# A change to a kernel

A Trainium2 kernel in raw Bass. Each change is traced through the code before it is run; then its result is given, and at the end why.

## The inputs

From the reference program:

~~~python
D_MODEL = 1024
BATCH = 1
SEQ = 512
DEPTH = 2
RW_HEADS = 8
RW_HEAD_DIM = 64
RW_WIDTH = RW_HEADS * RW_HEAD_DIM
RW_DECAY_RANK = 64
RW_ICLR_RANK = 64
RW_GATE_RANK = 128
RW_COLS = 3 * RW_WIDTH + RW_DECAY_RANK + RW_ICLR_RANK + RW_GATE_RANK
RW_GN_EPS = 64e-5
RET_HEADS = 4
RET_QK_DIM = 64
RET_V_DIM = 128
RET_QK_WIDTH = RET_HEADS * RET_QK_DIM
RET_V_WIDTH = RET_HEADS * RET_V_DIM
RET_COLS = 2 * RET_QK_WIDTH + 2 * RET_V_WIDTH
RET_CHUNK = 128
ROPE_BASE = 10000.0
SG_GROUPS = 4
SG_CHUNK = 128
SG_WIDTH = 512
SG_GROUP_DIM = SG_WIDTH // SG_GROUPS
SG_COLS = 2 * SG_WIDTH
N_BRANCH = 3
BRANCH_WIDTH = 512
GATE_COLS = N_BRANCH * D_MODEL
IN_COLS = RW_COLS + RET_COLS + SG_COLS + GATE_COLS
D_FF = 2816
CONV_WIDTH = 3
EPS = 1e-6
N_HEADS = 4
HEAD_DIM = 64
BR_WIDTH = N_HEADS * HEAD_DIM
N_BRANCH_2 = 5
N_MEM = 256
ROPE_THETA = 10000.0
Q_BLOCK = 128
DSA_TOPK_MAX = 256
IDX_HEADS = 4
IDX_DIM = 32
KV_LATENT = 128
NSA_KV_DIM = 64
CMP_LEN = 32
CMP_STRIDE = 16
def setup_inputs(seed=0):
    out = dict(first_inputs(seed))
    for name, value in second_inputs(seed + 1).items():
        if name != "x":
            out[name + "_2"] = value
    return out
def setup_inputs(seed=0):
    import zlib
    import numpy as np
    out = dict(_drawn_inputs(seed))
    spreads = {}
    factors = {'rw_w_up': 8.0,
     'rw_a0': 4.8,
     'rw_k_k': 4.971,
     'rw_k_a': 4.233,
     'rw_lnx_g': 4.426,
     'rw_lnx_b': 8.0,
     'sg_ln_g': 5.07,
     'sg_ln_b': 8.0,
     'ffn_conv_b': 3.88,
     'norm_g_2': 3.821,
     'kv_norm_2': 8.0,
     'nsa_pe_k_2': 8.0,
     'nsa_pe_v_2': 3.962,
     'nsa_wc1_k_2': 2.726,
     'nsa_wc2_k_2': 2.73,
     'mem_norm_2': 8.0,
     'final_norm_2': 2.788}
    for name, (base, spread) in spreads.items():
        noise = np.random.default_rng([zlib.crc32(name.encode()), seed]).standard_normal(out[name].shape)
        drawn = base * np.exp(spread * noise) if base else spread * noise
        out[name] = jnp.asarray(drawn.astype(out[name].dtype))
    for name, factor in factors.items():
        out[name] = (out[name] * factor).astype(out[name].dtype)
    return out
~~~

## The kernel

This version passes the check below. Parts that the changes do not touch are left out, as marked.

~~~python
from contextlib import ExitStack, contextmanager
import numpy as np
import concourse.bass as bass
import concourse.mybir as mybir
F32 = mybir.dt.float32
F32R = mybir.dt.float32r
I32 = mybir.dt.int32
ALU = mybir.AluOpType
ACT = mybir.ActivationFunctionType
AX = mybir.AxisListType
P = 128
T = 512
D = 1024
# ... lines 14 to 16 left out
NCH = T // CH
# ... lines 18 to 21 left out
RW_TILES, RET_TILES, SG_TILES = 14, 12, 8
# ... lines 23 to 27 left out
    at, out = 0, {}
# ... lines 29 to 37 left out
RCH = 64
NRC = T // RCH
# ... lines 40 to 43 left out
def constants1():
# ... lines 45 to 55 left out
    level = [(i >> (l + 1) == j >> (l + 1)) & ((i >> l) % 2 == 0) & ((j >> l) % 2 == 1) for l in range(6)]
# ... lines 57 to 61 left out
def constants1b():
# ... lines 63 to 69 left out
    inv = np.float32(1.0) / np.power(np.float32(10000.0), np.linspace(0, 1, 32, dtype=np.float32))
# ... lines 71 to 83 left out
    half = width // 2
# ... lines 85 to 95 left out
        self.engine, self.sem, self.n = engine, sem, 0
# ... lines 97 to 106 left out
        self.stack, self.used, self.count = ExitStack(), [], 0
ENDED = Semaphores()
@contextmanager
def phase(nc, *names, landed=()):
    stack, side = ExitStack(), "ab"[ENDED.count % 2]
    ENDED.count += 1
    sems = {name: stack.enter_context(nc.semaphore(f"{name}_{side}")) for name in names if not (landed and name in LANDED)}
# ... lines 114 to 120 left out
    ENDED.stack, ENDED.used = stack, list(sems.values())
# ... lines 122 to 128 left out
def stream(sp, sems, core, unit, count, blocks=KD, ring=RING, freed="split", ahead=False):
# ... lines 130 to 142 left out
def high_part(act, sems, core, s, half):
    width = s[1]
    act.copy(core.wh[:, half, 0:width], slot(core, s[0], s[1])[:, 0:width]).then_inc(sems["rounded"], 1)
def low_part(dve, sems, core, s, half):
    width = s[1]
# ... lines 148 to 154 left out
def three_passes(pe, bank, core, half, h_ready=None):
# ... lines 156 to 158 left out
        mm = block_passes(pe, bank, core, half, k, core.hh[:, k, :], core.hl[:, k, :], k == 0, k == KD - 1)
# ... lines 160 to 164 left out
def project(pe, sems, core, count, h_ready=None):
# ... lines 166 to 208 left out
def spread_root(pe, sems, core, first=0, bank=7):
    for c in range(NCH):
        mm = pe.matmul(core.banks[bank][:, c * CH:(c + 1) * CH], core.by_token[:, first + c:first + c + 1].to_broadcast([P, P]),
                       core.eye[:, :], start=True, stop=True)
# ... lines 213 to 236 left out
def norm_scale(dve, sems, own, x, root, gain, out, tiles=KD):
# ... lines 238 to 249 left out
def norm_high(act, sems, core, tmp, k):
    act.wait_ge(sems["raw"], k + 1)
    act.copy(core.hh[:, k, :], tmp[:, k % 4, :]).then_inc(sems["h_rounded"], 1)
# ... lines 253 to 260 left out
A_TILE = RW_TILES
GROUPS = T // P
LEVELS = 5
# ... lines 264 to 276 left out
def sequel(g, l, half):
    pieces = [(piece, c) for c in (2 * g - 2, 2 * g - 1) for piece in ("mix", "u", "ys")]
    n = 2 * (l - 1) + half
    return pieces[n] if g and n < len(pieces) else None
def rwkv(nc, core, layer, b, units, loads, y, landed):
    par, small, con, banks = core.par, core.small, core.con, core.banks
    x_flat = core.x[:, :, :].rearrange("p a t -> p (a t)")
    p, rate, gate, bonus, tok, staging = b["p_rw"], b["C"], b["D"], b["F"], b["tok"], b["staging"]
    decay, lw = b["B"], p[:, A_TILE:A_TILE + 4, :]
# ... lines 286 to 289 left out
    def col(name, n):
        return par[:, PAR1[name] + n:PAR1[name] + n + 1]
    one_less_ka, one_less_mu = core.tiny[:, 0:4], core.tiny[:, 4:18]
    mid, end, factor = core.tiny[:, 32:64], core.tiny[:, 64:96], core.tiny[:, 96:128]
    def by_chunk(t):
# ... lines 295 to 304 stand in the diff
        return ap.rearrange("p (j n) -> p j n", j=8)
# ... lines 306 to 312 stand in the diff
    inv, state = eight(b_flat[:, 0:T]), four(b_flat[:, 3 * T:3 * T + 256])
    inv_t = [eight(b_flat[:, (1 + s) * T:(2 + s) * T]) for s in range(2)]
    spare = 4 * KD * P
    xs = eight(core.ring[:, spare:spare + T])
    level_t = [eight(core.ring[:, spare + (1 + s) * T:spare + (2 + s) * T]) for s in range(2)]
    mix, u_out = (four(core.ring[:, spare + 3 * T + n * 256:spare + 3 * T + (n + 1) * 256]) for n in range(2))
    count = IN1_TILES
    u_high, u_low = b["u_high"], b["u_low"]
    gain, norm_tmp = par[:, PAR1["norm1"]:PAR1["norm1"] + 8], b["norm_tmp"]
# ... lines 322 to 328 stand in the diff
            def load(s):
                tile = RW_ORDER[s] if s < RW_TILES else s
                sp.dma_start(slot(core, s % RING, KD * P), units(tile)).then_inc(sems[LANDED[s % RING]], 16)
            def spill(s):
# ... lines 333 to 335 left out
            for dst, src in loads:
                sp.dma_start(dst, src).then_inc(sems["params"], 16)
# ... lines 338 to 348 left out
        def _(pe):
# ... lines 350 to 365 left out
            def fill(name):
                for n in range(taken[0], min(taken[0] + blocks[name], KD * (count - RW_TILES))):
                    tile_block(RW_TILES + n // KD, n % KD)
                taken[0] += blocks[name]
# ... lines 370 to 397 left out
            fill(("tail", 0))
            pe.wait_ge(sems["rkk"], 1)
            for m in range(4):
                product(16 + m, head, tmp[:, m, :])
            fill(("tail", 1))
# ... lines 403 to 502 stand in the diff
                    pe.wait_ge(sems["level_ready"], n)
                    if l == 1:
# ... lines 505 to 519 stand in the diff
                for piece in ("mix", "u", "ys"):
                    recur((piece, c))
                    fill((piece, c))
        @block.scalar
        def _(act):
# ... lines 525 to 527 left out
            def step(s):
# ... lines 529 to 532 left out
                if s < RW_TILES:
# ... lines 534 to 536 left out
                    act.mul(p[:, tile, :], banks[s % 2][:, :], one_less_mu[:, tile:tile + 1]).then_inc(sems["evacuated"], 1)
                else:
                    if s >= RW_TILES + 2:
                        act.wait_ge(sems[f"spilled{s % 2}"], 16 * ((s - RW_TILES) // 2))
                    act.copy(staging[:, s % 2, :], banks[s % 2][:, :]).then_inc(sems["evacuated"], 1)
# ... lines 542 to 554 left out
            for s in range(RW_TILES):
# ... lines 556 to 570 left out
                if s == 6:
# ... lines 572 to 577 left out
                    for m in range(4):
                        act.activation(grow[:, m, :], k[:, m, :], ACT.Square, scale=col("k_k", m)).then_inc(sems["keys_squared"], 1)
                if s == 7:
                    for m in range(4):
                        act.mul(kk[:, m, :], k[:, m, :], col("k_k", m)).then_inc(sems["scaled_keys"], 1)
# ... lines 583 to 585 left out
                if s == 10:
                    act.wait_ge(sems["exponents"], 1)
                    act.activation(lw, lw, ACT.Exp, scale=-DECAY_RATE).then_inc(sems["before_exp"], 1)
# ... lines 589 to 598 left out
                steps(("tail", n))
            def recur(piece):
                if piece is None:
                    return
# ... lines 603 to 623 stand in the diff
                    steps(("inv", g, l))
            for c in (NRC - 2, NRC - 1):
                for piece in ("mix", "u", "ys"):
                    recur((piece, c))
                    steps((piece, c))
        @block.gpsimd
        def _(pool):
            for g in range(GROUPS):
                pool.wait_ge(sems["masked"], 5 * g + 5)
                for l in range(1, LEVELS + 1):
                    n = LEVELS * g + l - 1
                    if n >= 2:
                        pool.wait_ge(sems["x_mm"], n - 1)
                    pool.tensor_tensor(level_t[n % 2], neg_nt(g % 2), small_mask("level", l), ALU.mult).then_inc(sems["level_ready"], 1)
        @block.vector
        def _(dve):
            own = Own(dve, sems["own"])
# ... lines 641 to 649 left out
            for s in range(RW_TILES):
# ... lines 651 to 660 left out
                dve.scalar_tensor_tensor(out=p[:, tile, 1:], in0=banks[s % 2][:, 0:T - 1], scalar=col("mu", tile), in1=p[:, tile, 1:],
                                         op0=ALU.mult, op1=ALU.add).then_inc(sems["mixed"], 1)
# ... lines 663 to 711 left out
            own(dve.tensor_tensor(rate[:, :, :], rate[:, :, :], kk, ALU.mult))
# ... lines 713 to 718 left out
            own(dve.tensor_tensor(lw, lw, kk, ALU.mult))
            own.settle()
            dve.wait_ge(sems["grown"], 2)
            own(dve.tensor_tensor(rate[:, :, :], rate[:, :, :], grow, ALU.mult))
# ... lines 723 to 725 left out
            own.settle()
            own(dve.memset(state, 0.0))
            own.settle()
# ... lines 729 to 764 stand in the diff
                lows(("pair", g))
                dve.wait_ge(sems["init"], 2 * g + 2)
                for l in range(1, LEVELS + 1):
# ... lines 768 to 770 left out
                    else:
                        lows(("inv", g, l - 1))
                    if l < LEVELS:
# ... lines 774 to 784 stand in the diff
            for c in (NRC - 2, NRC - 1):
# ... lines 786 to 792 stand in the diff
def slots_of(slots, count):
    blocks, done, total = dict(slots), {}, 0
    for name, n in slots:
# ... lines 796 to 799 left out
class Extra:
    def __init__(self, unit, first, count, slots, banks, staging):
        self.unit, self.first, self.count, self.banks, self.staging = unit, first, count, banks, staging
# ... lines 803 to 806 left out
def extra_load(sp, sems, core, e, t):
    sp.dma_start(slot(core, t % RING, KD * P), e.unit(e.first + t)).then_inc(sems[LANDED[t % RING]], 16)
# ... lines 809 to 811 left out
def load_merge(sp, core, n, slot_w, width, src):
    sp.dma_start(core.ring[:, n * slot_w:n * slot_w + width], src).then_inc(core.landed[2][n], 16)
def extra_transfers(sp, sems, core, e, begun=False):
    def spill(t):
        if t >= 0:
            sp.wait_ge(sems["evacuated"], t + 1)
            sp.dma_start(core.g_spill[e.first + t], e.staging[t % 2]).then_inc(sems[SPILLED[t % 2]], 16)
# ... lines 819 to 826 left out
    for half in range(2):
# ... lines 828 to 835 left out
        mm = block_passes(pe, e.bank(t)[:, :], core, t % 2, k, core.hh[:, k, :], core.hl[:, k, :], k == 0, k == KD - 1)
# ... lines 837 to 845 left out
def extra_evacuations(act, sems, core, e, name):
    while e.act_at < e.done.get(name, 0):
# ... lines 848 to 851 left out
        act.copy(e.staging[t % 2], e.bank(t)[:, :]).then_inc(sems["evacuated"], 1)
# ... lines 853 to 865 left out
def branches(nc, core, b, y_rw, y, y_sg, e, first_gates):
    con, banks, ident, par, small = core.con_b, core.banks, core.ident, core.par, core.small_b
# ... lines 868 to 873 left out
    def table(name, n):
        return con[:, CONST1B[name]:CONST1B[name] + n]
    def par_at(name, m):
        return par[:, PAR1[name] + m:PAR1[name] + m + 1]
    with phase(nc, *EXTRA, "tables", "qk_landed", "v_landed", "sv_landed", "su_landed", "g_landed", "small_landed", "mean_mm",
# ... lines 879 to 881 left out
               "masked", "mix_mm", "rw_done") as (block, sems):
# ... lines 883 to 898 left out
        def _(pe):
            def fill(n):
                extra_products(pe, sems, core, e, n)
# ... lines 902 to 964 left out
                    pe.wait_ge(sems["y_out"], 2 * c)
# ... lines 966 to 986 left out
            pe.wait_ge(sems["y_out"], 2 * NCH)
# ... lines 988 to 997 left out
            pe.wait_ge(sems["masked"], 1)
# ... lines 999 to 1007 left out
                mm.then_inc(sems["mix_mm"], 1)
# ... lines 1009 to 1027 left out
                act.copy(b["vt"][:, c, :], banks[(5, 7)[c % 2]][:, :]).then_inc(sems["v_out"], 1)
# ... lines 1029 to 1039 left out
                    act.copy(y[:, half::2, c * CH:(c + 1) * CH], wide(banks[(1, 7)[half]][:, 0:256], 2)).then_inc(sems["y_out"], 1)
# ... lines 1041 to 1056 left out
                act.copy(b["vt"][:, c, :], banks[(1, 7)[c % 2]][:, :]).then_inc(sems["sg_t_out"], 1)
            taken("turned")
        @block.vector
        def _(dve):
            own = Own(dve, sems["own"])
            scale = 64 ** -0.5
            def rotate(i):
                src = (q if i < 2 else k)[:, i % 2, :]
# ... lines 1065 to 1100 left out
                dve.tensor_tensor(wide(b["kt"][:, c, :], 4), wide(banks[c % 2][:, 0:256], 4), kdec, ALU.mult).then_inc(sems["k_out"], 1)
# ... lines 1102 to 1114 left out
            own.tell(sems["masked"])
# ... lines 1116 to 1134 left out
            dve.wait_ge(sems["y_out"], 2 * NCH)
# ... lines 1136 to 1152 left out
                dve.wait_ge(sems["mix_mm"], m + 1)
                own(dve.tensor_tensor(y_sg[:, m, :], sg_u[:, m, :], banks[sum_banks[m]][:, :], ALU.mult))
            own.settle()
def merge(nc, core, layer, gates, branch, out_units, ys, highs, lows, blocks, merged, gate, part, following, stored, reload, loads=()):
    n_br = len(ys)
    kept = stored.shape[2]
    own = n_br - kept
    per = own + 1
    count = KD * per
    banks, x = core.banks, core.x
# ... lines 1163 to 1166 left out
    with nc.sbuf_tensor(f"squares{core.count}", [P, 3, T], F32) as core.squares, \
# ... lines 1168 to 1170 left out
        def width(n):
            return branch_w if n < count and n % per == own else wide_w
        def place(n):
            at = (n % RING) * slot_w
            return core.ring[:, at:at + width(n)]
# ... lines 1176 to 1330 left out
def ffn(nc, core, up_units, down_units, conv, high, low, landed, following, loads, rope=None, final=None):
    par, banks, x = core.par, core.banks, core.x
# ... lines 1333 to 1336 left out
    with nc.sbuf_tensor(f"squares{core.count}", [P, 3, T], F32) as core.squares, \
# ... lines 1338 to 1342 left out
        def place(n):
            at = (n % RING) * width(n)
            return core.ring[:, at:at + width(n)]
# ... lines 1346 to 1432 left out
            own = Own(dve, sems["own"])
# ... lines 1434 to 1500 left out
def split_weights(nc, core, blocks=KD):
    core.count = core.count + 1
    with nc.sbuf_tensor(f"weights_high{core.count}", [P, 2, blocks * P], F32R) as core.wh, \
            nc.sbuf_tensor(f"weights_low{core.count}", [P, 2, blocks * P], F32R) as core.wl:
# ... lines 1505 to 1507 left out
        def buf(stack, name, shape, dt=F32):
            return stack.enter_context(nc.sbuf_tensor(f"{name}{layer}", [P] + shape, dt))
        core.hh, core.hl = buf(outer, "h_high1", [KD, T], F32R), buf(outer, "h_low1", [KD, T], F32R)
# ... lines 1511 to 1513 left out
        core.con = buf(outer, "con1_sb", [NCONST1])
# ... lines 1515 to 1549 left out
        one, other = core.landed[0:2]
# ... lines 1551 to 1635 left out
    at = np.arange(896)[None, :] - 384
# ... lines 1637 to 1640 left out
    tok = np.arange(4)[None, :, None] * P + i[:, :, None]
# ... lines 1642 to 1645 left out
    inv = np.stack([10000.0 ** (-np.float32(2.0) * (np.arange(P) % (w // 2)).astype(np.float32) / np.float32(w))
                    * np.where(np.arange(P) % w < w // 2, -1, 1) for w in (64, 32)], 1)
# ... lines 1648 to 1655 left out
        self.positions, self.inv = placed("positions_sb", [T], I32, 12)[:, :], placed("inverse_sb", [2], F32, 13)[:, :]
        self.loads = ((self.positions, positions.to_broadcast([P, T])), (self.inv, w["con2"][:, CONST2["inv"]:CONST2["inv"] + 2]))
def rope_vector(dve, sems, own, r, m):
    turn = 2 * np.pi
# ... lines 1660 to 1680 left out
        own(dve.scalar_tensor_tensor(out=a, in0=t, scalar=-(high, middle, low)[m - 6], in1=a, op0=ALU.mult, op1=ALU.add))
# ... lines 1682 to 1704 left out
        self.gain, self.next_gain, self.both = gain, next_gain, both
# ... lines 1706 to 1730 left out
    first, both, mean = (core.by_token[:, n * NCH:(n + 1) * NCH] for n in (1, 0, 2))
# ... lines 1732 to 1745 left out
def project2(nc, core, units, b, p, gain, tmp, u_high, u_low, loads, landed, last_gain=None):
    con, small, par, banks, tables = b["con"], core.small, core.par, core.banks, b["tables"]
# ... lines 1748 to 1758 left out
    x_flat = core.x[:, :, :].rearrange("p a t -> p (a t)")
# ... lines 1760 to 1762 left out
    turn, mem_tmp = tmp[:, 0:2, :], tmp[:, 2:4, :].rearrange("p a (c n) -> p (a c) n", c=2)
# ... lines 1764 to 1792 left out
                    sp.wait_ge(sems["turned"], r - 1)
# ... lines 1794 to 1814 left out
                    sp.wait_ge(sems["turned"], 2)
# ... lines 1816 to 2055 left out
            own = Own(dve, sems["own"])
# ... lines 2057 to 2073 left out
                    own.tell(sems["turned"])
# ... lines 2075 to 2126 left out
def attention(nc, core, b, pairs, forgotten, e, first_gates):
    banks, ident = core.banks, core.ident2
    stats, probs, turned, score = b["stats"], b["probs"], b["probsT"], b["score"]
# ... lines 2130 to 2143 left out
    def half(h):
        return slice(64 * h, 64 * h + 64)
    with phase(nc, *EXTRA, "cum_mm", "cum_out", "logit_mm", "masked", "exped", "inverted", "ready", "scaled", "t_mm", "t_out", "pv_mm",
               "y_out", "own", "ranked", "replaced") as (block, sems):
# ... lines 2148 to 2159 left out
                    pe.wait_ge(sems["masked"], s - 1)
# ... lines 2161 to 2186 left out
                    pe.wait_ge(sems["y_out"], done)
# ... lines 2188 to 2212 left out
                act.wait_ge(sems["masked"], s + 1)
# ... lines 2214 to 2246 left out
        def _(dve):
            own = Own(dve, sems["own"])
            def mask(s):
                if not has(s):
                    return
                if s == 0:
                    dve.wait_ge(sems["cum_out"], NH)
                if s >= 3:
                    dve.wait_ge(sems["t_mm"], 2 * s - 4)
                dve.wait_ge(sems["logit_mm"], s + 1)
                w = width(s)
                for h in range(2):
                    own(dve.tensor_tensor_reduce(out=probs[s % 3][:, h, 0:w], in0=banks[2 * (s % 2) + h][:, 0:w],
                                                 in1=pair(s)["mask"](h, steps[s][1]), scale=1.0, scalar=NEG * 1e-5, op0=ALU.add,
                                                 op1=ALU.max, accum_out=stats[:, s % 3, h:h + 1]))
                own.settle()
                dve.tensor_scalar(stats[:, s % 3, 2:4], stats[:, s % 3, 0:2], -SCALE, None, ALU.mult).then_inc(sems["masked"], 1)
# ... lines 2264 to 2306 left out
            dve.wait_ge(sems["y_out"], len(finished))
def stick_breaking(nc, core, b, p, e):
    con, banks = b["con"], core.banks
    tl = TILES2
    width = [T - j * P for j in range(4)]
    at = [sum(width[:j]) for j in range(5)]
# ... lines 2313 to 2323 left out
        at = 384 if j == 3 else 0
# ... lines 2325 to 2355 left out
                    extra_products(pe, sems, core, e, ("first", h))
# ... lines 2357 to 2370 left out
                    pe.wait_ge(sems["y_out"], h)
# ... lines 2372 to 2413 left out
            own = Own(dve, sems["own"])
# ... lines 2415 to 2461 left out
                                  ALU.mult).then_inc(sems["y_out"], 1)
            dve.wait_ge(sems["y_out"], 4)
class TwoBuffers:
    def __init__(self, queries, others):
        self.queries, self.others = queries, others
    def __getitem__(self, at):
        rows, tiles, tokens = at
# ... lines 2469 to 2473 left out
def block2_layer(nc, core, layer, w, con, tables):
    with ExitStack() as outer:
        def buf(stack, name, shape, dt=F32, rows=P):
            return stack.enter_context(nc.sbuf_tensor(f"{name}{layer}", [rows] + shape, dt))
        tl = TILES2
        queries = buf(outer, "queries", [Q_TILES, T])
        core.hh, core.hl = buf(outer, "h_high3", [KD, T], F32R), buf(outer, "h_low3", [KD, T], F32R)
# ... lines 2481 to 2484 left out
        others = buf(inner, "others", [STORED2 - Q_TILES, T])
# ... lines 2486 to 2493 left out
        with split_weights(nc, core), nc.sbuf_tensor(f"norm_tmp3{layer}", [P, 4, T], F32) as tmp:
# ... lines 2495 to 2504 left out
        x_flat = core.x[:, :, :].rearrange("p a t -> p (a t)")
        beside_stick = 5
        with ExitStack() as stack:
            b["cum"], b["stats"] = buf(stack, "cum", [2, T]), buf(stack, "stats", [3, 6])
            with ExitStack() as scratch:
# ... lines 2510 to 2517 left out
                with nc.sbuf_tensor(f"rel{layer}", [P, 4, T], F32) as b["rel"], nc.sbuf_tensor(f"stick_low{layer}", [P, 2, KD * P], F32R) as core.wl:
# ... lines 2519 to 2531 left out
                def pair(name, m, k, values, mask, keys=grow, triangle=None, row=None, first=True, last=True):
# ... lines 2533 to 2536 left out
                pairs = []
# ... lines 2538 to 2568 left out
        with split_weights(nc, core, 2 * N_BR2), nc.sbuf_tensor(f"y_high2{layer}", [P, 10, T], F32R) as y_high, \
                nc.sbuf_tensor(f"y_low2{layer}", [P, 10, T], F32R) as y_low, nc.sbuf_tensor(f"part2{layer}", [P, 2, T], F32) as part, \
                nc.sbuf_tensor(f"stored2{layer}", [P, 2, N_STORED, T], F32) as stored:
            ys, highs, lows = ([a[:, 2 * n:2 * n + 2, :] for n in range(N_BR2)] for a in (queries, y_high, y_low))
            merge(nc, core, layer, gates, lambda d: w["branch2"][layer * KD + d], lambda d: w["out2"][layer * KD + d], ys, highs, lows, 2,
                  merged, gate, part, following, stored, ((core.x[:, :, :], core.x_spill),), loads)
def layout2(i):
    w = i["w_in_2"]
    at, c = 0, {}
# ... lines 2578 to 2590 left out
    def rows(v, k):
# ... lines 2592 to 2608 left out
def program(nc, w, positions, out):
    core = Core()
    ENDED.stack, ENDED.used, ENDED.count = ExitStack(), [], 0
    core.x_spill = nc.dram_tensor("x_spill", (P, KD, T), F32, kind="Internal").ap()
    core.g_spill = nc.dram_tensor("g_spill", (KD * N_STORED, P, T), F32, kind="Internal").ap()
    core.t_spill = nc.dram_tensor("t_spill", (P, 4, T), F32, kind="Internal").ap()
    core.p_spill = nc.dram_tensor("p_spill", (RET_TILES + SG_TILES, P, T), F32, kind="Internal").ap()
    with ExitStack() as stack:
        def buf(ctx, name, shape):
            return ctx.enter_context(nc.sbuf_tensor(name, [P] + shape, F32))
        core.x, core.ring = buf(stack, "x", [KD, T]), buf(stack, "ring", [RING_COLUMNS])
        core.slots = core.ring
        core.count = 0
# ... lines 2622 to 2628 stand in the diff
        core.eye, core.by_token = buf(stack, "eye", [P]), buf(stack, "by_token", [3 * NCH + 1])
        with ExitStack() as ctx:
            core.par = buf(ctx, "par1_sb", [NPAR1])
            with nc.sbuf_tensor("squares0", [P, 3, T], F32) as core.squares, \
                    phase(nc, "x0", "x1", "x2", "x3", "loaded", "filled", *ROOT) as (block, sems):
                @block.sync
                def _(sp):
                    for n in range(4):
                        sp.dma_start(core.x[:, 2 * n:2 * n + 2, :], w["x"][:, 2 * n:2 * n + 2, :]).then_inc(sems[f"x{n}"], 16)
                    loads = ((core.par[:, 0:NPAR1], w["par1"][0]), (core.eye[:, :], w["con1"][:, CONST1["ident"]:CONST1["ident"] + P]),
                             (gains[:, :], w["gains"]))
                    for dst, src in loads:
                        sp.dma_start(dst, src).then_inc(sems["loaded"], 16)
# ... lines 2642 to 2697 left out
~~~

## The check

Each version is built for the chip and then run in the instruction-level simulator with its race detector on. The run must end, and the outputs must be finite and agree with the reference within bounds. A version can fail by a data race, a semaphore race, a deadlock, NaN or inf, wrong values, a read of memory that it has not written, or a refusal by the build. The simulator fills memory that was never written with NaN and refuses most reads of bytes that still belong to an earlier tile. The race detector takes semaphore waits and drains, with what follows from them, as order. Queue order serves between TensorE's matmuls and transposes, except in the row-tile case below; on another engine it does not order a compute instruction's write after an earlier compute instruction's read, whatever the distance. It also counts as data races, when nothing orders them, two engines on one PSUM bank and 32-partition quadrant, reads included; two matmuls from different row tiles of one tiling mode into one bank and quadrant; and two Pool instructions in which different Q7 cores both read or both write the same 16 partitions, the cores being counted from each operand's start partition. A wait on an engine's compute instruction covers its earlier compute instructions. Most reads of SBUF or PSUM bytes last written under another tensor's name are refused, padding included.

## Change 1, to the kernel above

~~~diff
--- before.py
+++ after.py
@@ -295,10 +295,24 @@
         return t.rearrange("p (m c) -> p m c", m=4)
     def table(name, n):
         return con[:, CONST1[name]:CONST1[name] + n]
-    def nq(s, cc):
-        return x_flat[:, (2 * s + cc) * T:(2 * s + cc + 1) * T].rearrange("p (m n) -> p m n", m=4)
-    def pq(s, cc):
-        return x_flat[:, (4 + 2 * s + cc) * T:(5 + 2 * s + cc) * T].rearrange("p (m n) -> p m n", m=4)
+    def item(cc, m):
+        return 4 * (m // 2) + 2 * cc + m % 2
+    def eight_pairs(at):
+        return x_flat[:, at * T:(at + 2) * T].rearrange("p (j n) -> p j n", j=8)
+    def nq(s):
+        return eight_pairs(2 * s)
+    def pq(s):
+        return eight_pairs(4 + 2 * s)
+    def of_chunk(ap, cc):
+        return ap.rearrange("p (k c i) n -> p k c i n", k=2, c=2)[:, :, cc, :, :]
+    def half(h):
+        return slice(64 * h, 64 * h + 64)
+    def token_half(h, m):
+        return half(h if m < 2 else 1 - h)
+    def both_banks(n, at, width):
+        return core.bank_pairs[n][:, :].rearrange("p (k f) -> p k f", k=2)[:, :, at:at + width]
+    def in_pairs(ap, n):
+        return ap.rearrange("p k (i n) -> p k i n", n=n)
     def neg_nt(s):
         return x_flat[:, 2 * s * T:(2 * s + 2) * T].rearrange("p (j n) -> p j n", j=8)[:, :, RCH:P]
     def eight(ap):
@@ -306,7 +320,7 @@
     def four(ap):
         return ap.rearrange("p (m n) -> p m n", m=4)
     def mask(name):
-        return table(name, P).rearrange("p (o n) -> p o n", o=1).to_broadcast([P, 4, P])
+        return table(name, P).rearrange("p (o q n) -> p o q n", o=1, q=1).to_broadcast([P, 2, 2, P])
     def small_mask(name, l=0):
         at = CONST1[name] + l * RCH
         return con[:, at:at + RCH].rearrange("p (o n) -> p o n", o=1).to_broadcast([P, 8, RCH])
@@ -322,7 +336,7 @@
     with phase(nc, *LANDED, "projected", "evacuated", "scaled", "mixed", "rounded", "split", *NORM, *OPENING, "params", "x_spilled",
                "spilled0", "spilled1", "less_ready", "hidden", "prep_mm", "prep_out", "key_factor", "keys_squared", "scaled_keys", "exponents",
                "before_exp", "grown", "rkk", "ready", "tok_mm", "tok_out", "pair_mm", "masked", "init", "level_ready", "x_mm", "x_out",
-               "inv_mm", "inv_out", "invT_mm", "invT_out", "mix_mm", "mix_out", "u_mm", "u_out", "ys_mm", "s_ready", "y_out",
+               "inv_mm", "inv_out", "invT_mm", "invT_out", "mix_mm", "mix_out", "u_mm", "u_out", "ys_mm", "s_ready", "y_out", "y_half",
                "own", "own_act", landed=landed) as (block, sems):
         @block.sync
         def _(sp):
@@ -403,100 +417,142 @@
             fill(("tail", 2))
             pe.wait_ge(sems["ready"], 1)
             ident = table("ident64", RCH)
-            def half(h):
-                return slice(64 * h, 64 * h + 64)
-            def turn(g, i, bank, src):
+            kinds = [(i, k) for i in range(2) for k in range(2)]
+            def turn(g, n, at, src):
                 for cc in range(2):
                     t = slice((2 * g + cc) * RCH, (2 * g + cc + 1) * RCH)
-                    for m in range(4):
-                        at = cc * 256 + m * 64
+                    for i, k in kinds:
+                        col, m = at + (2 * cc + i) * 64, 2 * k + i
                         for h in range(2):
-                            mm = pe.matmul(bank[half(h), at:at + 64], src[half(h), m, t], ident[half(h), :], start=True, stop=True)
-                mm.then_inc(sems["tok_mm"], 1)
-            def pairs(g, cc, bank, left):
+                            mm = pe.matmul(banks[2 * n + k][token_half(h, m), col:col + 64], src[half(h), m, t], ident[half(h), :],
+                                           start=True, stop=True)
+                return mm
+            def pairs(g, cc, n):
                 t = slice((2 * g + cc) * RCH, (2 * g + cc + 1) * RCH)
-                for m in range(4):
-                    for h in range(2):
-                        both = p[half(h), m:A_TILE + m + 1:A_TILE, t]
-                        mm = pe.matmul(bank[half(h), m * P:(m + 1) * P].rearrange("p (q n) -> p q n", q=2), left[half(h), m, t], both,
-                                       start=True, stop=True)
+                for q, left in enumerate((rate, k)):
+                    for i, kind in kinds:
+                        m = 2 * kind + i
+                        for h in range(2):
+                            both = p[half(h), m:A_TILE + m + 1:A_TILE, t]
+                            out = banks[2 * n + kind][token_half(h, m), 256 * q + i * P:256 * q + (i + 1) * P]
+                            mm = pe.matmul(out.rearrange("p (q n) -> p q n", q=2), left[half(h), m, t], both, start=True, stop=True)
                 mm.then_inc(sems["pair_mm"], 1)
             def transposed_pairs(g):
                 for cc in range(2):
                     t = slice((2 * g + cc) * RCH, (2 * g + cc + 1) * RCH)
-                    for m in range(4):
-                        at = cc * 256 + m * 64
+                    for i, kind in kinds:
+                        col, m = (2 * cc + i) * 64, 2 * kind + i
                         for h in range(2):
-                            mm = pe.matmul(banks[4][half(h), at:at + 64], lw[half(h), m, t], rate[half(h), m, t], start=True, stop=True)
+                            mm = pe.matmul(banks[4 + kind][token_half(h, m), col:col + 64], lw[half(h), m, t], rate[half(h), m, t],
+                                           start=True, stop=True)
                 mm.then_inc(sems["pair_mm"], 1)
-            def levels(bank, left, right, name):
+            items = [(j, kind) for j in range(4) for kind in range(2)]
+            def level_x(left):
+                for j, kind in items:
+                    for h in range(2):
+                        at = token_half(h, 2 * kind)
+                        mm = pe.matmul(banks[4 + kind][half(h), j * 64:(j + 1) * 64], left[at, 4 * kind + j, :], inv[at, 4 * kind + j, :],
+                                       start=True, stop=True)
+                mm.then_inc(sems["x_mm"], 1)
+            def level_inv(s):
+                for j, kind in items:
+                    for h in range(2):
+                        at = token_half(h, 2 * kind)
+                        mm = pe.matmul(banks[4 + kind][at, 256 + j * 64:256 + (j + 1) * 64], inv_t[s][half(h), 4 * kind + j, :],
+                                       xs[half(h), 4 * kind + j, :], start=True, stop=True)
+                mm.then_inc(sems["inv_mm"], 1)
+            def level_inv_t(s):
                 for j in range(8):
                     for h in range(2):
-                        mm = pe.matmul(bank[half(h), j * 64:(j + 1) * 64], left[half(h), j, :], right[half(h), j, :], start=True, stop=True)
-                mm.then_inc(sems[name], 1)
+                        mm = pe.matmul(banks[2][half(h), j * 64:(j + 1) * 64], xs[half(h), j, :], inv_t[s][half(h), j, :],
+                                       start=True, stop=True)
+                mm.then_inc(sems["invT_mm"], 1)
             def recur(piece):
                 if piece is None:
                     return
                 what, c = piece
                 g, cc = c // 2, c % 2
                 s, t = g % 2, slice(c * RCH, (c + 1) * RCH)
-                kt, vt, bt = (tok[:, s, i, :].rearrange("p (j n) -> p j n", j=8)[:, 4 * cc:4 * cc + 4, :] for i in (1, 0, 2))
-                bank = banks[7]
+                kt, vt, bt = (eight(tok[:, s, i, :]) for i in (1, 0, 2))
+                first, second = banks[6], banks[7]
+                def place(bank, at, h, m, lhsT, rhs, start, stop):
+                    return pe.matmul(bank[half(h), at:at + 64], lhsT, rhs, start=start, stop=stop)
                 if what == "mix":
                     pe.wait_ge(sems["s_ready"], c + 1)
                     pe.wait_ge(sems["masked"], 5 * g + 5)
                     if c:
-                        pe.wait_ge(sems["y_out"], c)
-                    for m in range(4):
+                        pe.wait_ge(sems["y_out"], 2 * c)
+                    for i in range(2):
                         for h in range(2):
-                            pe.matmul(bank[half(h), m * 64:(m + 1) * 64], lw[half(h), m, t], state[half(h), m, :], start=True, stop=False)
+                            pe.matmul(first[half(h), i * 64:(i + 1) * 64], lw[half(h), i, t], state[half(h), i, :], start=True, stop=False)
                         for h in range(2):
-                            mm = pe.matmul(bank[half(h), m * 64:(m + 1) * 64], pq(s, cc)[half(h), m, RCH:P], vt[half(h), m, :],
-                                           start=False, stop=True)
+                            at, j = half(1 - h), item(cc, 2 + i)
+                            pe.matmul(second[half(h), P + i * 64:P + (i + 1) * 64], pq(s)[at, j, RCH:P], vt[at, j, :],
+                                      start=True, stop=True)
+                        for h in range(2):
+                            j = item(cc, i)
+                            pe.matmul(first[half(h), i * 64:(i + 1) * 64], pq(s)[half(h), j, RCH:P], vt[half(h), j, :],
+                                      start=False, stop=True)
+                    for i in range(2):
+                        for h in range(2):
+                            mm = pe.matmul(first[half(h), P + i * 64:P + (i + 1) * 64], lw[half(h), 2 + i, t], state[half(h), 2 + i, :],
+                                           start=True, stop=True)
                     mm.then_inc(sems["mix_mm"], 1)
                 if what == "u":
-                    pe.wait_ge(sems["mix_out"], c + 1)
+                    pe.wait_ge(sems["mix_out"], 2 * c + 2)
                     pe.wait_ge(sems["invT_out"], LEVELS * (g + 1))
-                    for m in range(4):
+                    for i, kind in kinds:
+                        m = 2 * kind + i
                         for h in range(2):
-                            mm = pe.matmul(bank[half(h), 256 + m * 64:256 + (m + 1) * 64], inv_t[s][half(h), 4 * cc + m, :],
-                                           mix[half(h), m, :], start=True, stop=True)
+                            mm = pe.matmul(banks[6 + kind][token_half(h, m), 256 + i * 64:256 + (i + 1) * 64],
+                                           inv_t[s][half(h), item(cc, m), :], mix[half(h), m, :], start=True, stop=True)
                     mm.then_inc(sems["u_mm"], 1)
                 if what == "ys":
                     pe.wait_ge(sems["u_out"], c + 1)
-                    for m in range(4):
-                        y_at, s_at = slice(m * 64, (m + 1) * 64), slice(256 + m * 64, 256 + (m + 1) * 64)
+                    for i in range(2):
+                        y_at, y2_at, s_at = (slice(n + i * 64, n + (i + 1) * 64) for n in (0, P, 256))
+                        m, j, m2, j2 = i, item(cc, i), 2 + i, item(cc, 2 + i)
+                        rows, others = [half(h) for h in range(2)], [half(1 - h) for h in range(2)]
                         for h in range(2):
-                            pe.matmul(bank[half(h), y_at], state[half(h), m, :], r[half(h), m, t], start=True, stop=False)
+                            pe.matmul(first[rows[h], y_at], state[rows[h], m, :], r[rows[h], m, t], start=True, stop=False)
                         for h in range(2):
-                            pe.matmul(bank[half(h), y_at], vt[half(h), m, :], pq(s, cc)[half(h), m, 0:RCH], start=False, stop=False)
+                            pe.matmul(second[rows[h], y2_at], vt[others[h], j2, :], pq(s)[others[h], j2, 0:RCH], start=True, stop=False)
                         for h in range(2):
-                            pe.matmul(bank[half(h), y_at], u_out[half(h), m, :], nq(s, cc)[half(h), m, 0:RCH], start=False, stop=True)
+                            pe.matmul(first[rows[h], y_at], vt[rows[h], j, :], pq(s)[rows[h], j, 0:RCH], start=False, stop=False)
                         for h in range(2):
-                            pe.matmul(bank[half(h), s_at], kt[half(h), m, :], vt[half(h), m, :], start=True, stop=False)
+                            pe.matmul(second[rows[h], y2_at], u_out[others[h], m2, :], nq(s)[others[h], j2, 0:RCH], start=False, stop=True)
                         for h in range(2):
-                            mm = pe.matmul(bank[half(h), s_at], bt[half(h), m, :], u_out[half(h), m, :], start=False, stop=True)
+                            pe.matmul(first[rows[h], y_at], u_out[rows[h], m, :], nq(s)[rows[h], j, 0:RCH], start=False, stop=True)
+                        for h in range(2):
+                            pe.matmul(second[rows[h], s_at], kt[others[h], j2, :], vt[others[h], j2, :], start=True, stop=False)
+                        for h in range(2):
+                            pe.matmul(first[rows[h], s_at], kt[rows[h], j, :], vt[rows[h], j, :], start=True, stop=False)
+                        for h in range(2):
+                            pe.matmul(second[rows[h], s_at], bt[others[h], j2, :], u_out[others[h], m2, :], start=False, stop=True)
+                        for h in range(2):
+                            pe.matmul(first[rows[h], s_at], bt[rows[h], j, :], u_out[rows[h], m, :], start=False, stop=True)
+                        for h in range(2):
+                            mm = pe.matmul(first[rows[h], y2_at], state[rows[h], m2, :], r[rows[h], m2, t], start=True, stop=True)
                     mm.then_inc(sems["ys_mm"], 1)
             for g in range(GROUPS):
                 s = g % 2
                 if g:
+                    pe.wait_ge(sems["inv_out"], (LEVELS - 1) * g)
+                    pe.wait_ge(sems["x_out"], LEVELS * g)
+                turn(g, 2, 0, v)
+                turn(g, 2, 256, k).then_inc(sems["tok_mm"], 1)
+                if g:
                     pe.wait_ge(sems["masked"], 5 * g)
-                turn(g, 0, banks[2], v)
-                turn(g, 1, banks[3], k)
-                pe.wait_ge(sems["tok_out"], 3 * g + 1)
-                turn(g, 2, banks[2], rate)
+                    pe.wait_ge(sems["invT_out"], LEVELS * g)
+                turn(g, 1, 0, rate).then_inc(sems["tok_mm"], 1)
                 fill(("tok", g))
+                pe.wait_ge(sems["tok_out"], 3 * g + 2)
+                pairs(g, 0, 2)
                 pe.wait_ge(sems["tok_out"], 3 * g + 3)
-                if g:
-                    pe.wait_ge(sems["x_out"], LEVELS * g)
-                pairs(g, 0, banks[2], rate)
-                pairs(g, 0, banks[3], k)
+                pairs(g, 1, 1)
+                fill(("pair", g))
+                pe.wait_ge(sems["masked"], 5 * g + 2)
                 transposed_pairs(g)
-                fill(("pair", g))
-                pe.wait_ge(sems["masked"], 5 * g + 1)
-                pairs(g, 1, banks[2], rate)
-                pe.wait_ge(sems["masked"], 5 * g + 2)
-                pairs(g, 1, banks[3], k)
                 fill(("init", g))
                 for l in range(1, LEVELS + 1):
                     n = LEVELS * g + l
@@ -505,15 +561,15 @@
                         pe.wait_ge(sems["init"], 2 * g + 2)
                     else:
                         pe.wait_ge(sems["inv_out"], (LEVELS - 1) * g + l - 1)
-                    levels(banks[4], level_t[(n - 1) % 2], inv, "x_mm")
+                    level_x(level_t[(n - 1) % 2])
                     recur(sequel(g, l, 0))
                     fill(("x", g, l))
                     pe.wait_ge(sems["x_out"], n)
                     if n > 1:
                         pe.wait_ge(sems["invT_out"], n - 1)
                     if l < LEVELS:
-                        levels(banks[5], inv_t[s], xs, "inv_mm")
-                    levels(banks[6], xs, inv_t[s], "invT_mm")
+                        level_inv(s)
+                    level_inv_t(s)
                     recur(sequel(g, l, 1))
                     fill(("inv", g, l))
             for c in (NRC - 2, NRC - 1):
@@ -603,21 +659,22 @@
                 what, c = piece
                 if what == "mix":
                     act.wait_ge(sems["mix_mm"], c + 1)
-                    act.mul(mix, four(banks[7][:, 0:256]), -1.0).then_inc(sems["mix_out"], 1)
+                    act.mul(mix, four(banks[6][:, 0:256]), -1.0).then_inc(sems["mix_out"], 1)
                 if what == "u":
                     act.wait_ge(sems["u_mm"], c + 1)
-                    act.copy(u_out, four(banks[7][:, 256:512])).then_inc(sems["u_out"], 1)
+                    act.copy(u_out.rearrange("p (k i) n -> p k i n", k=2), in_pairs(both_banks(3, 256, P), 64)).then_inc(sems["u_out"], 1)
             for g in range(GROUPS):
                 if g >= 2:
                     act.wait_ge(sems["ys_mm"], 2 * g - 2)
                 for i in range(3):
-                    act.wait_ge(sems["tok_mm"], 3 * g + i + 1)
-                    act.copy(tok[:, g % 2, i, :], banks[(2, 3, 2)[i]][:, :]).then_inc(sems["tok_out"], 1)
+                    turned = both_banks((2, 2, 1)[i], (0, 256, 0)[i], 256)
+                    act.wait_ge(sems["tok_mm"], 2 * g + (1, 1, 2)[i])
+                    act.copy(tok[:, g % 2, i, :].rearrange("p (k f) -> p k f", k=2), turned).then_inc(sems["tok_out"], 1)
                 for name in ("tok", "pair", "init"):
                     steps((name, g))
                 for l in range(1, LEVELS + 1):
                     act.wait_ge(sems["x_mm"], LEVELS * g + l)
-                    act.copy(xs, eight(banks[4][:, :])).then_inc(sems["x_out"], 1)
+                    act.copy(xs.rearrange("p (k i) n -> p k i n", k=2), in_pairs(both_banks(2, 0, 256), 64)).then_inc(sems["x_out"], 1)
                     recur(sequel(g, l, 0))
                     steps(("x", g, l))
                     recur(sequel(g, l, 1))
@@ -729,36 +786,54 @@
             dve.sem_inc(sems["s_ready"], 1)
             dve.sem_inc(sems["ready"], 1)
             lows(("tail", 2))
+            def second_kind(bank):
+                return bank[:, P:2 * P].rearrange("p (i n) -> p i n", i=2)
             def recur(piece):
-                if piece is None or piece[0] != "ys":
+                if piece is None or piece[0] == "u":
                     return
-                c = piece[1]
+                what, c = piece
+                if what == "mix":
+                    dve.wait_ge(sems["mix_mm"], c + 1)
+                    dve.wait_ge(sems["mix_out"], 2 * c + 1)
+                    dve.tensor_tensor(mix[:, 2:4, :], mix[:, 2:4, :], second_kind(banks[7]), ALU.subtract).then_inc(sems["mix_out"], 1)
+                    return
                 dve.wait_ge(sems["ys_mm"], c + 1)
+                t = slice(c * RCH, (c + 1) * RCH)
                 if c < NRC - 1:
-                    own(dve.tensor_tensor(state, state, four(banks[7][:, 256:512]), ALU.add))
+                    by_kind = state.rearrange("p (k i) n -> p k i n", k=2)
+                    own(dve.tensor_tensor(by_kind, by_kind, in_pairs(both_banks(3, 256, P), 64), ALU.add))
                     own.settle()
                     dve.tensor_tensor(state, state, by_chunk(factor)[:, :, c:c + 1].to_broadcast([P, 4, 64]), ALU.mult)\
                         .then_inc(sems["s_ready"], 1)
-                dve.tensor_copy(y[:, :, c * RCH:(c + 1) * RCH], four(banks[7][:, 0:256])).then_inc(sems["y_out"], 1)
+                dve.tensor_copy(y[:, 0:2, t], banks[6][:, 0:P].rearrange("p (i n) -> p i n", i=2)).then_inc(sems["y_out"], 1)
+                dve.tensor_copy(y[:, 2:4, t], second_kind(banks[6])).then_inc(sems["y_half"], 1)
+                dve.wait_ge(sems["y_half"], c + 1)
+                dve.tensor_tensor(y[:, 2:4, t], y[:, 2:4, t], second_kind(banks[7]), ALU.add).then_inc(sems["y_out"], 1)
             for g in range(GROUPS):
                 s = g % 2
                 lows(("tok", g))
                 if g >= 2:
                     dve.wait_ge(sems["ys_mm"], 2 * g - 2)
-                dve.wait_ge(sems["pair_mm"], 5 * g + 1)
-                dve.tensor_tensor(nq(s, 0), four(banks[2][:, :]), mask("mask_nq"), ALU.mult).then_inc(sems["masked"], 1)
-                dve.wait_ge(sems["pair_mm"], 5 * g + 2)
-                dve.tensor_tensor(pq(s, 0), four(banks[3][:, :]), mask("mask_pq"), ALU.mult).then_inc(sems["masked"], 1)
-                dve.wait_ge(sems["pair_mm"], 5 * g + 3)
+                dve.wait_ge(sems["pair_mm"], 3 * g + 1)
+                dve.tensor_tensor(of_chunk(nq(s), 0), in_pairs(both_banks(2, 0, 256), P), mask("mask_nq"), ALU.mult)\
+                    .then_inc(sems["masked"], 1)
+                dve.tensor_tensor(of_chunk(pq(s), 0), in_pairs(both_banks(2, 256, 256), P), mask("mask_pq"), ALU.mult)\
+                    .then_inc(sems["masked"], 1)
+                dve.wait_ge(sems["pair_mm"], 3 * g + 2)
+                dve.tensor_tensor(of_chunk(nq(s), 1), in_pairs(both_banks(1, 0, 256), P), mask("mask_nq"), ALU.mult)\
+                    .then_inc(sems["masked"], 1)
+                dve.tensor_tensor(of_chunk(pq(s), 1), in_pairs(both_banks(1, 256, 256), P), mask("mask_pq"), ALU.mult)\
+                    .then_inc(sems["masked"], 1)
+                dve.wait_ge(sems["pair_mm"], 3 * g + 3)
                 if g:
                     dve.wait_ge(sems["x_mm"], LEVELS * g)
-                dve.tensor_tensor(inv, eight(banks[4][:, :]), small_mask("level0"), ALU.mult).then_inc(sems["masked"], 1)
-                dve.wait_ge(sems["pair_mm"], 5 * g + 4)
-                dve.tensor_tensor(nq(s, 1), four(banks[2][:, :]), mask("mask_nq"), ALU.mult).then_inc(sems["masked"], 1)
-                dve.wait_ge(sems["pair_mm"], 5 * g + 5)
-                dve.tensor_tensor(pq(s, 1), four(banks[3][:, :]), mask("mask_pq"), ALU.mult).then_inc(sems["masked"], 1)
+                dve.tensor_tensor(inv.rearrange("p (k i) n -> p k i n", k=2), in_pairs(both_banks(2, 0, 256), 64),
+                                  small_mask("level0").rearrange("p (k i) n -> p k i n", k=2), ALU.mult).then_inc(sems["masked"], 1)
                 dve.wait_ge(sems["masked"], 5 * g + 5)
-                own(dve.tensor_tensor(inv_t[s], neg_nt(s), small_mask("level", 0), ALU.mult))
+                own(dve.tensor_tensor(inv_t[s][:, 0:4, :], neg_nt(s)[:, 0:4, :], small_mask("level", 0)[:, 0:4, :], ALU.mult))
+                for h in range(2):
+                    other = half(1 - h)
+                    own(dve.tensor_tensor(inv_t[s][half(h), 4:8, :], neg_nt(s)[other, 4:8, :], small_mask("level", 0)[other, 4:8, :], ALU.mult))
                 dve.tensor_tensor(inv, inv, small_mask("ident64"), ALU.add).then_inc(sems["init"], 1)
                 own.settle()
                 dve.tensor_tensor(inv_t[s], inv_t[s], small_mask("ident64"), ALU.add).then_inc(sems["init"], 1)
@@ -774,11 +849,12 @@
                         dve.wait_ge(sems["inv_mm"], (LEVELS - 1) * g + l)
                         if l > 1:
                             dve.wait_ge(sems["inv_out"], (LEVELS - 1) * g + l - 1)
-                        dve.tensor_tensor(inv, inv, eight(banks[5][:, :]), ALU.add).then_inc(sems["inv_out"], 1)
+                        by_kind = inv.rearrange("p (k i) n -> p k i n", k=2)
+                        dve.tensor_tensor(by_kind, by_kind, in_pairs(both_banks(2, 256, 256), 64), ALU.add).then_inc(sems["inv_out"], 1)
                     dve.wait_ge(sems["invT_mm"], LEVELS * g + l)
                     if l > 1:
                         dve.wait_ge(sems["invT_out"], LEVELS * g + l - 1)
-                    dve.tensor_tensor(inv_t[s], inv_t[s], eight(banks[6][:, :]), ALU.add).then_inc(sems["invT_out"], 1)
+                    dve.tensor_tensor(inv_t[s], inv_t[s], eight(banks[2][:, :]), ALU.add).then_inc(sems["invT_out"], 1)
                     recur(sequel(g, l, 1))
                     lows(("x", g, l))
                 lows(("inv", g, LEVELS))
@@ -786,7 +862,7 @@
                 for piece in ("mix", "u", "ys"):
                     recur((piece, c))
                     lows((piece, c))
-            dve.wait_ge(sems["y_out"], NRC)
+            dve.wait_ge(sems["y_out"], 2 * NRC)
             own.settle()
 SPILLED = ["spilled0", "spilled1"]
 EXTRA = [*LANDED, "projected", "evacuated", "rounded", "split", *SPILLED]
@@ -2622,7 +2698,8 @@
         core.landed = [[stack.enter_context(nc.semaphore(f"{side}_{name}")) for name in LANDED] for side in ("one", "other", "third")]
         core.root, core.ones, core.eps, core.tiny = (buf(stack, "root", [T]), buf(stack, "ones", [P]), buf(stack, "eps", [2]),
                                                      buf(stack, "tiny", [128]))
-        core.banks = [stack.enter_context(nc.psum_tensor(f"bank{n}", [P, T], F32)) for n in range(8)]
+        core.bank_pairs = [stack.enter_context(nc.psum_tensor(f"banks{n}", [P, 2 * T], F32)) for n in range(4)]
+        core.banks = [core.bank_pairs[n // 2][:, (n % 2) * T:(n % 2 + 1) * T] for n in range(8)]
         core.gains, core.both_gains, core.zeros = buf(stack, "gains", [2 * KD]), buf(stack, "both_gains", [KD]), buf(stack, "zeros", [N_MEM])
         gains = core.gains
         core.par2 = buf(stack, "par2_sb", [NPAR2])
~~~

### Trace

1. Hunks in order.
   - Helpers: `nq(s)`/`pq(s)` become eight-item views of `x_flat`. `item`, `of_chunk`, `half`, `token_half`, `both_banks` and `in_pairs` are added, and `mask` becomes 4-D.
   - Semaphores: `y_half` is added.
   - PE: `turn`, `pairs`, `transposed_pairs`, the levels and `recur` now write bank pairs 2/3, 4/5 and 6/7. Heads with m >= 2 cross partition halves. `tok_mm` falls to 2 and `pair_mm` to 3 per group; `y_out` rises to 2 per chunk and `mix_out` to 2.
   - ACT: reads of two banks at once, and `mix` taken from bank 6 alone.
   - DVE: a `mix` piece, a split `y`, reordered masks, and a half swap into `inv_t`.
   - `program`: four PSUM tensors of `[P, 2 * T]`, with `core.banks` as views of them.

2. Index map. `turn` puts (cc, i) at column `at + (2 * cc + i) * 64` of bank `2n + k`. The ACT copy through `both_banks` lays k outermost, so the 64-wide item is 4k + 2cc + i. `item(cc, m)` gives 4(m//2) + 2cc + m%2; for m=3, cc=1 that is 7, and 4+2+1 = 7. `of_chunk` splits `(k c i)` in the same order. The largest column is 256 + 192 + 64 = 512, so no output leaves its bank.

3. Do two row tiles meet in one bank and quadrant?
   - Straight is input `half(h)` to output `half(h)`; crossed is to the other half.
   - `turn`, `pairs` and `transposed_pairs`: even bank straight, odd bank crossed.
   - `level_x`: for kind 1, `at = token_half(h, 2)` is half 1-h and the output is `half(h)`, crossed in bank 5. `level_inv` reads `half(h)` and writes `at`, also crossed in bank 5.
   - `level_inv_t` is straight in bank 2, which `turn` and `pairs` also use straight.
   - `recur`: each `first` (bank 6) product is straight; each `second` (bank 7) product reads `others`/`half(1 - h)` and is crossed. `u` goes to `banks[6 + kind]` by `token_half`, consistent with that.
   - Every bank half thus receives one row tile throughout, which closes the question for the printed products.

4. Are the crossed values the right ones?
   - For m >= 2 the token-row tiles (`tok`, `nq`, `pq`, `inv`, `level_t`) hold head h in half 1-h.
   - `level_x` multiplies two crossed operands into straight `xs`. `inv_t` is made straight by `inv_t[s][half(h), 4:8, :]` from `neg_nt(s)[other, 4:8, :]`.
   - `level_inv` returns crossed results for `inv`; `level_inv_t` returns straight ones for `inv_t`.
   - `mix` for m >= 2: the state part is `first[half(h), P + i*64]` and the pair part is `second[half(h), P + i*64]`, both head h in half h. ACT negates the first and DVE subtracts the second, giving -(a+b).
   - `u` reads straight `inv_t` and `mix` and writes crossed `u_out`; `ys` reads `u_out[others[h], m2, :]`.
   - `y` for m2 is bank 6 columns 128:256 plus bank 7 columns 128:256, and DVE adds both. State sums lie at 256:384 of both banks, matching `both_banks(3, 256, P)`. The algebra agrees.

5. Accumulation bits. The PSUM page of the Trainium skill says a first matmul clears the bits of its whole bank over the quadrants written.
   - In `ys`, bank 6 order per i is y start, y, y end; s start, s end; then y2 as a single product. Bank 7 is y2 start, y2 end, s start, s end. No start falls inside an open group of its own bank and half.
   - In `mix`, bank 6 opens, bank 7 gets a single product, then bank 6 closes; the last loop's starts come after both groups have closed.

6. Bank ownership at group starts, trip g=1.
   - `turn` into 4/5 waits `inv_out` 4 and `x_out` 5, the last DVE and ACT reads there. `turn` into 2/3 waits `masked` 5 and `invT_out` 5.
   - ACT takes `tok_mm` 3, 3, 4. `pairs(g, 0, 2)` waits `tok_out` 5, `pairs(g, 1, 1)` waits 6.
   - DVE reads at `pair_mm` 4 and 5; `transposed_pairs` waits `masked` 7, so both reads of 4/5 are over.
   - `level_x(1)` waits `init` 4, after all five masks; the `inv` read of 4/5 ends by then, and so do the reads of 2/3.
   - Inside a level, `x_out` precedes `level_inv` on 4/5, and `inv_out` precedes the next `level_x`.
   - Last trip, g=3: `inv_out` 12, `x_out` 15, `masked` 15; the same shape.

7. For g=0 no wait but `ready` guards 4/5 and 2/3. Which banks the earlier `product` calls use, and who evacuates them, stands in left-out lines. The printed DVE order puts `ready` after its preparation and after `dve.wait_ge(sems["grown"], 2)`, so nothing shown exposes a race. This stays an unread place.

8. Banks 6/7 and the counts, c=0, 3, 7.
   - `mix` waits `y_out` 0 (skipped), 6, 14. DVE makes two increments per chunk, so that covers both halves of chunk c-1 and its state reads.
   - DVE waits `mix_out` 1, 7, 15: its own earlier increments number c, so ACT's c+1 must be in. Can ACT run one chunk ahead and meet it falsely? No: ACT's next needs `mix_mm` c+2, which PE reaches only past `u`, where it waits `mix_out` 2c+2.
   - ACT reads 6 and DVE then reads 7; PE writes neither until 2c+2. ACT then reads both for `u` while DVE is past `mix`. `ys` waits `u_out`.
   - `y_half` waits c+1 around the read-modify-write of `y[:, 2:4, t]`. The end wait is 2 * 8 = 16.

9. Does the new DVE wait on `mix` stop the pipeline?
   - By `sequel`, n=0 is `mix` at level 1 half 0, n=2 is `ys` at level 2 half 0, n=3 is `mix` at level 2 half 1. DVE must already handle half 0 for `ys` n=2; that call lies in left-out lines before the `inv` update.
   - At level 1, PE issues `mix` right after `level_x`, before `level_inv`, and ACT evacuates it after `xs`; DVE then goes on to `inv_mm`.
   - At level 2, PE issues it after `level_inv_t`, where DVE has done `invT_out`. PE's fill of that place comes after `mix`, so no later `lows` is needed first.
   - In the tail loop all three engines take `mix` at the same place. No cycle appears.

10. Overwrites in SBUF.
    - `mix` is rewritten after `mix_mm` c+1, and PE's `u` of c-1 is earlier on the queue. `u_out` follows `u_mm` in the same way.
    - `nq`, `pq` and `inv_t` of group g wait `ys_mm` 2g-2 (g=2: 2, chunks 0 and 1 done). `inv` waits `x_mm` 5g, and that `level_x` itself waited on `inv_out`.
    - The two half writes into `inv_t` pass through `own`, settled before the identity add.

11. Operand legality.
    - The half-swapping op has both SBUF inputs starting in the same quadrant, only the output differing; the VectorE page's hang rule concerns two inputs in different quadrants, so it does not apply.
    - All patterns are partition plus at most three dims. Each DVE op has one PSUM input. The advanced-details page allows one instruction to read several PSUM banks.
    - Each matmul output stays in one bank. Four tensors of 4 KiB fill the 16 KiB of PSUM exactly, as eight banks did. A row tile at 64 with a column tile at 0 matches the operands' starts.

12. Weighing. No printed line yields a fault. The riskiest new access is DVE's read of bank 7 and of `mix[:, 2:4, :]` in the new piece, closed by `dve.wait_ge(sems["mix_out"], 2 * c + 1)` with PE's `pe.wait_ge(sems["mix_out"], 2 * c + 2)`. The remaining doubt is the unseen use of banks 4 and 5 before group 0, which would show as a bank race. The forecast is a pass.

Verdict before the run: it passes the check (chance of passing: 82 in 100).

### Result

The version passed the check. It also gave the right result on a Trainium2 chip.

## Why change 1 passed

A near version failed with a data race:

~~~text
PsumBankConflict: PSUM bank conflict (core 0): Activation READ(banks2) and the earlier PE WRITE(banks2) both use PSUM bank 4, partitions 0-31, and nothing orders them: the earlier instruction is PE instruction #465 and engine Activation is only synchronized with PE instructions through #456.
Prior Instruction I-802 :  PE Matmult out=[dt.float32@banks2_set+384:[[1024, 64], [1, 64]]] in=[dt.float32@con1_sb0_set+960:[[1536, 64], [1, 64]], dt.float32@p_rw0_set+2112:[[9216, 64], [1, 64]]] start_tensor_calc=True stop_tensor_calc=True tile_size=(64, 64) tile_position=(0, 0) 
[cut]
~~~

From that version to this one:

~~~diff
--- before.py
+++ after.py
@@ -427,5 +427,5 @@
                             mm = pe.matmul(banks[2 * n + k][token_half(h, m), col:col + 64], src[half(h), m, t], ident[half(h), :],
                                            start=True, stop=True)
-                mm.then_inc(sems["tok_mm"], 1)
+                return mm
             def pairs(g, cc, n):
                 t = slice((2 * g + cc) * RCH, (2 * g + cc + 1) * RCH)
@@ -437,5 +437,5 @@
                             out = banks[2 * n + kind][token_half(h, m), 256 * q + i * P:256 * q + (i + 1) * P]
                             mm = pe.matmul(out.rearrange("p (q n) -> p q n", q=2), left[half(h), m, t], both, start=True, stop=True)
-                    mm.then_inc(sems["pair_mm"], 1)
+                mm.then_inc(sems["pair_mm"], 1)
             def transposed_pairs(g):
                 for cc in range(2):
@@ -541,9 +541,9 @@
                     pe.wait_ge(sems["x_out"], LEVELS * g)
                 turn(g, 2, 0, v)
-                turn(g, 2, 256, k)
+                turn(g, 2, 256, k).then_inc(sems["tok_mm"], 1)
                 if g:
                     pe.wait_ge(sems["masked"], 5 * g)
                     pe.wait_ge(sems["invT_out"], LEVELS * g)
-                turn(g, 1, 0, rate)
+                turn(g, 1, 0, rate).then_inc(sems["tok_mm"], 1)
                 fill(("tok", g))
                 pe.wait_ge(sems["tok_out"], 3 * g + 2)
@@ -668,6 +668,6 @@
                     act.wait_ge(sems["ys_mm"], 2 * g - 2)
                 for i in range(3):
-                    act.wait_ge(sems["tok_mm"], 3 * g + i + 1)
                     turned = both_banks((2, 2, 1)[i], (0, 256, 0)[i], 256)
+                    act.wait_ge(sems["tok_mm"], 2 * g + (1, 1, 2)[i])
                     act.copy(tok[:, g % 2, i, :].rearrange("p (k f) -> p k f", k=2), turned).then_inc(sems["tok_out"], 1)
                 for name in ("tok", "pair", "init"):
@@ -815,17 +815,15 @@
                 if g >= 2:
                     dve.wait_ge(sems["ys_mm"], 2 * g - 2)
-                dve.wait_ge(sems["pair_mm"], 5 * g + 1)
+                dve.wait_ge(sems["pair_mm"], 3 * g + 1)
                 dve.tensor_tensor(of_chunk(nq(s), 0), in_pairs(both_banks(2, 0, 256), P), mask("mask_nq"), ALU.mult)\
                     .then_inc(sems["masked"], 1)
-                dve.wait_ge(sems["pair_mm"], 5 * g + 2)
                 dve.tensor_tensor(of_chunk(pq(s), 0), in_pairs(both_banks(2, 256, 256), P), mask("mask_pq"), ALU.mult)\
                     .then_inc(sems["masked"], 1)
-                dve.wait_ge(sems["pair_mm"], 5 * g + 3)
+                dve.wait_ge(sems["pair_mm"], 3 * g + 2)
                 dve.tensor_tensor(of_chunk(nq(s), 1), in_pairs(both_banks(1, 0, 256), P), mask("mask_nq"), ALU.mult)\
                     .then_inc(sems["masked"], 1)
-                dve.wait_ge(sems["pair_mm"], 5 * g + 4)
                 dve.tensor_tensor(of_chunk(pq(s), 1), in_pairs(both_banks(1, 256, 256), P), mask("mask_pq"), ALU.mult)\
                     .then_inc(sems["masked"], 1)
-                dve.wait_ge(sems["pair_mm"], 5 * g + 5)
+                dve.wait_ge(sems["pair_mm"], 3 * g + 3)
                 if g:
                     dve.wait_ge(sems["x_mm"], LEVELS * g)
~~~

The place most easily broken is the sharing of banks 4 and 5 by two turns: v in columns 0:256, k in 256:512. The ACT copy of the v columns touches the bank that PE is still filling with k. Disjoint columns do not help: the PSUM page of the Trainium skill and the check both count conflicts per bank and 32-partition quadrant.

The passing version has `turn` only `return mm`. It attaches the increment once, in `turn(g, 2, 256, k).then_inc(sems["tok_mm"], 1)`, and ACT's first two copies both wait for 2g+1. PE then leaves the pair alone until `pe.wait_ge(sems["tok_out"], 3 * g + 2)`.

The near version incremented inside `turn`, and ACT's first copy waited for 3g+1, which the v turn alone meets. Its message names a PE write at `banks2_set+384`: bank 4, column 256 + 2 * 64, the k turn with cc = 1, i = 0. Activation's read of bank 4 was synchronized only through #456, while the write is #465.

`pairs` had the same defect: an increment per q let DVE read columns 0:256 while columns 256:512 were being written. One increment after both q, with waits 3g+1 and 3g+2, closes that; the near run stopped earlier, so that race is not run.

The trace in hindsight. The forecast was right. Step 6 decided it with "ACT takes `tok_mm` 3, 3, 4", DVE's reads at `pair_mm` 4 and 5, and the `tok_out` and `masked` waits; all recount correctly. It did not say why the first two ACT copies must share one value: a copy of half a bank may not start while PE fills the other half. Step 12 named the `mix` piece as riskiest instead.

Step 11 is false in "Each DVE op has one PSUM input": state times factor and the identity adds have none; at most one is the true count.

Step 7 rested on left-out lines about banks before group 0, and step 9 partly on left-out DVE level lines; the simulator pass settles both doubts for the check, and the chip gave the right result.

To carry over. When tiles are packed side by side into one PSUM bank, check that a reader on another engine waits for the last matmul into that bank and quadrant, not just the last one into the columns it reads, or that PE holds the later matmuls into it until that reader has finished.
